# A change to a kernel

A Trainium2 kernel in raw Bass. Each change is traced through the code before it is run; then its result is given, and at the end why.

## The inputs

From the reference program:

~~~python
D_MODEL = 1024
BATCH = 1
SEQ = 256
DEPTH = 2
N_META = 16
BLOCK = 128
PAD = BLOCK - N_META
MLA_HEADS = 8
MLA_NOPE = 64
MLA_ROPE = 32
MLA_QK = MLA_NOPE + MLA_ROPE
MLA_V = 64
Q_LORA = 384
KV_LORA = 256
ROPE_BASE = 10000.0
FOX_HEADS = 8
FOX_DIM = 64
CONV_WIDTH = 3
D_FF = 4 * D_MODEL
EPS = 1e-6
NEG = -1e30
N_EVEN = (DEPTH + 1) // 2
N_ODD = DEPTH // 2
ATTN_SPLITS = (Q_LORA, KV_LORA, MLA_ROPE, FOX_HEADS * FOX_DIM, FOX_HEADS * FOX_DIM, FOX_HEADS * FOX_DIM, FOX_HEADS)
ATTN_IN = Q_LORA + KV_LORA + MLA_ROPE + 3 * FOX_HEADS * FOX_DIM + FOX_HEADS
MIX_OUT = MLA_HEADS * MLA_V + FOX_HEADS * FOX_DIM
N_MIXERS = 2
N_ATTN_LAYERS = (DEPTH + 1) // 2
N_MLSTM_LAYERS = DEPTH // 2
DA_HEADS = 8
DA_HEAD_DIM = 64
DA_V_DIM = 2 * DA_HEAD_DIM
DA_PROJ = 3 * DA_HEADS * 2 * DA_HEAD_DIM
Q_BLOCK = 128
REL_BUCKETS = 32
REL_MAX_DIST = 128
ML_HEADS = 4
ML_V_DIM = D_MODEL // ML_HEADS
ML_QK_DIM = ML_V_DIM // 2
ML_CHUNK = 64
CONV_WIDTH_2 = 4
D_FF_2 = 4 * D_MODEL
def setup_inputs(seed=0):
    out = dict(first_inputs(seed))
    for name, value in second_inputs(seed + 1).items():
        if name != "x":
            out[name + "_2"] = value
    return out
def setup_inputs(seed=0):
    import zlib
    import numpy as np
    out = dict(_drawn_inputs(seed))
    spreads = {}
    factors = {'g_mix': 3.331,
     'g_mlp': 3.057,
     'g_cq': 8.0,
     'g_ckv': 8.0,
     'g_q_mla': 8.0,
     'g_k_mla': 8.0,
     'g_q_fox': 8.0,
     'g_k_fox': 8.0,
     'b_forget': 64.0,
     'attn_lambda_q1_2': 200.0,
     'attn_lambda_k1_2': 3.395,
     'attn_lambda_q2_2': 23.208,
     'mlstm_norm_2': 13.216,
     'mlstm_b_i_2': 200.0,
     'mlstm_conv_b_2': 200.0,
     'mlstm_head_norm_2': 128.321,
     'rel_bias_2': 4.664,
     'attn_norm_2': 8.0,
     'attn_lambda_k2_2': 8.0,
     'attn_subln_2': 8.0,
     'mlp_norm_2': 8.0,
     'mlstm_conv_w_2': 4.613}
    for name, (base, spread) in spreads.items():
        noise = np.random.default_rng([zlib.crc32(name.encode()), seed]).standard_normal(out[name].shape)
        drawn = base * np.exp(spread * noise) if base else spread * noise
        out[name] = __import__('jax').numpy.asarray(drawn.astype(out[name].dtype))
    for name, factor in factors.items():
        out[name] = (out[name] * factor).astype(out[name].dtype)
    return out
~~~

## The kernel

This version passes the check below. Parts that the changes do not touch are left out, as marked.

~~~python
from contextlib import ExitStack
import concourse.bass as bass
from concourse import mybir
F32 = mybir.dt.float32
F32R = mybir.dt.float32r
ALU = mybir.AluOpType
ACT = mybir.ActivationFunctionType
P = 128
D = 1024
KB = D // P
N_META, SEQ = 16, 256
T = N_META + SEQ
HALO = N_META - 2
# ... lines 14 to 21 left out
HEADS = 8
NOPE, ROPE, QK, DV = 64, 32, 96, 64
Q_LORA, KV_LORA = 384, 256
CQB, CKVB = Q_LORA // P, KV_LORA // P
FOX = 64
# ... lines 27 to 29 left out
S = SEQ
TS = S // P
BUCKETS = 32
# ... lines 33 to 37 left out
RING = 4
# ... lines 39 to 50 left out
def shape_constants():
# ... lines 52 to 60 left out
    onehot = np.zeros((BUCKETS + 1, 3 * P), f)
# ... lines 62 to 107 left out
VEC_B = [("attn_norm_2", 8, P), ("attn_subln_2", 1, P), ("mlstm_norm_2", 8, P), ("mlstm_conv_w_2", 32, P),
         ("mlstm_conv_b_2", 8, P), ("mlstm_head_norm_2", 8, P), ("mlp_norm_2", 16, P), ("final_norm_2", 8, P),
         ("mlstm_b_i_2", 1, ML_HEADS), ("mlstm_b_f_2", 1, ML_HEADS)]
def rows_of(vecs):
    at, n = {}, 0
    for name, r, _ in vecs:
        at[name] = n
        n += r
    return at, n
def build(nc, d, out):
    blocks, base = plan()
    n_blocks = len(blocks)
    B = {k: v[0] for k, v in base.items()}
    G = {k: v[1] for k, v in base.items()}
    last_block = {}
    for b, (_, g, _) in enumerate(blocks):
# ... lines 124 to 132 left out
    row_b, nb = rows_of(VEC_B)
    FULL, HALOED, LAST = (0, T), (HALO, T - HALO), (N_META, S)
# ... lines 135 to 140 left out
    with ExitStack() as ctx:
        D_KEYS = 6
        HALF, O_ACT = D // 2, 384
        def sb(name, shape, dt=F32, at=ctx):
            return at.enter_context(nc.sbuf_tensor(name, shape, dt))
        def sem(name):
            return ctx.enter_context(nc.semaphore(name))
        PS = ctx.enter_context(nc.psum_tensor("PS", [P, 8, 512], F32))
        raw = [sb(f"raw{i}", [P, 2 * D]) for i in range(RAW)]
        whi = [sb(f"whi{i}", [P, D], F32R) for i in range(RING)]
        wlo = [sb(f"wlo{i}", [P, D], F32R) for i in range(RING)]
        h = sb("h", [P, KB * T])
        x2, y2 = sb("x2", [P, KB * 2 * T], F32R), sb("y2", [P, KB * 2 * T], F32R)
        xh, xl, yh, yl = (x2, 0), (x2, T), (y2, 0), (y2, T)
        ident, ones = sb("ident", [P, P]), sb("ones", [P, P])
        vrow_a, vrow_b = sb("vrow_a", [na, P]), sb("vrow_b", [nb, P])
        vec_a, vec_b = sb("vec_a", [P, na]), sb("vec_b", [P, nb])
        eps = sb("eps", [P, 2])
        lnv, rstd, rstd2 = sb("lnv", [P, T]), sb("rstd", [P, T]), sb("rstd2", [P, T])
# ... lines 160 to 165 stand in the diff
        rel_many = nc.dram_tensor("rel_many", (P, HEADS * 3 * P), F32, kind="Internal").ap()
        with ExitStack() as s:
            hid2 = sb("hid2", [P, FB * 2 * (T - HALO)], F32R, s)
            hh, hl = (hid2, 0), (hid2, 1)
            h_tok, o_gain, o_sq = sb("h_tok", [P, TS, D], F32, s), sb("o_gain", [P, D], F32, s), sb("o_sq", [P, HALF], F32, s)
            o_tok, o_out = h[:, 0:TS * D].rearrange("p (a d) -> p a d", a=TS), h_tok
            o_sums, o_st = sb("o_sums", [P, TS, 2], F32, s), sb("o_st", [P, 6, TS], F32, s)
        N_Z = 8
# ... lines 174 to 180 stand in the diff
            az = sb("az", [P, N_Z, NT * TQ], F32, s)
            asq, ars = sb("asq", [P, 4, T], F32, s), sb("ars", [P, 4, T], F32, s)
            c2 = sb("c2", [P, (CQB + CKVB) * 2 * T], F32R, s)
            ch, cl = (c2, 0), (c2, T)
            vtok, otok = sb("vtok", [TQ, NT, 2 * HEADS * DV], F32, s), sb("otok", [TQ, 2, NT, P], F32, s)
# ... lines 186 to 206 left out
        with ExitStack() as s:
            mz = sb("mz", [P, 2 * KB * S], F32, s)
            mqk, mt1 = sb("mqk", [P, KB * S], F32, s), sb("mt1", [P, KB * S], F32, s)
            mvt = sb("mvt", [P, TS, D], F32, s)
# ... lines 211 to 213 left out
            m_cut = sb("m_cut", [P, S], F32, s)
            m_e, m_p = sb("m_e", [P, 2, TS, S], F32, s), sb("m_p", [P, 2, TS, S], F32, s)
# ... lines 216 to 222 stand in the diff
            hsq_ready hss hln hrs hnorm vt_t vt_ev
            a_s a_max a_exp a_t a_pt a_o a_half a_on a_ot cc_w0 cc_acc cc_y
            d_rt d_rtok d_zero d_hi d_lo d_s d_max d_exp d_ratio d_first d_prob d_t d_pt d_o d_osq d_ss d_ln d_rs d_res lam_dot lam_exp lam_done
            ms_done mg_zero m_scaled mq_first mq_conv mq_conv_odd mq_odd_step mq_log mq_arg mq_exp mq_done ms_log ms_arg mg_abs mg_ln mg_rows mg_t mg_u
            m_arg m_w m_causal m_s m_pr m_nd m_abs m_dmax m_rden m_hn m_hsq m_ss m_ln m_rs m_out""".split()
        Z = {n: sem(n) for n in names}
        w_hi, w_lo, w_used, psum_read = Z["w_hi"], Z["w_lo"], Z["w_used"], Z["psum_read"]
# ... lines 230 to 265 left out
        def at(buf, n, tok):
            if isinstance(buf, tuple):
                return buf[0][:, bass.ds(n * (2 * T) + (buf[1] + tok[0]), tok[1])]
            return buf[:, bass.ds(n * T + tok[0], tok[1])]
# ... lines 270 to 287 left out
        def gain(n, k):
            which, col = GAIN[n]
            return (vec_a if which == "a" else vec_b)[:, bass.ds(k + col, 1)]
        def va(name, k=0, lo=0, hi=P):
            return vec_a[lo:hi, row_a[name] + k:row_a[name] + k + 1]
        def vb(name, k=0, lo=0, hi=P):
            return vec_b[lo:hi, row_b[name] + k:row_b[name] + k + 1]
        def f32(ap):
            return ap.bitcast(F32)
        def kpn(w):
            return w.rearrange("(k p) n -> p k n", p=P)
        def bank(stage, o):
            if stage == "d_in":
# ... lines 301 to 311 stand in the diff
        QK_AT = (0, 2, 3, 1, 7, 9, 8, 10)
        QK_POOL = (2, 4, 7)
# ... lines 314 to 319 left out
        S_AT = (11, 14, 17, 20)
        D_AT = (13, 16, 19, 22)
# ... lines 322 to 328 stand in the diff
        LATENT = {13: 4, 15: 2, 16: 3, 17: 0, 18: 1}
        LATENT_SQ = (act_r[:, 0, :], act_r[:, 1, :], act_s[:, 0, :], act_s[:, 1, :], tmp[:, 0, :])
# ... lines 331 to 369 left out
        def _(sp):
            def load(g, src, i=0, width=2 * P, kbs=KB):
                if g >= RAW:
                    sp.wait_ge(w_lo, i + (last_block[g - RAW] + 1))
                dst = raw[g % RAW][:, 0:kbs * width].rearrange("p (k c) -> p k c", k=kbs)
                sp.dma_start(dst, src).then_inc(raw_ready[g % RAW], 16)
# ... lines 376 to 378 left out
            def mlp(m):
                with sp.Fori(0, FB // 8) as i:
                    for jj in range(4):
                        load(G[f"up{m}"] + jj, kpn(UPW[m])[:, :, bass.ds(i * D + jj * 2 * P, 2 * P)], i * 8)
                if m == 3:
                    for g in range(16):
                        rows = slice(g % 8 * HALF, (g % 8 + 1) * HALF)
                        load(G["dn3"] + g, kpn(DNW[m][rows, :])[:, :, o_cols(g // 8)], width=4 * P, kbs=4)
                    return
                with sp.Fori(0, 2) as i:
                    for jj in range(8):
                        ng, kc = jj // 4, jj % 4
# ... lines 391 to 400 stand in the diff
            load(G["a_flog"], kpn(wa)[:, :, COL_FLOG:COL_FLOG + HEADS], width=HEADS)
            linear("a_rest", wa, [fv, fq + half, fk + half, fv + half, 4 * P, 2 * P, 0])
# ... lines 403 to 423 left out
            for a in range(TS):
                sp.wait_ge(Z["out_right"], a + 1)
                sp.dma_start(out[0, a * P:(a + 1) * P, O_ACT:D], o_out[:, a, O_ACT:D]).then_inc(Z["out_sent"], 16)
            sp.wait_ge(Z["out_sent"], 2 * 16 * TS)
        @block.scalar
        def _(act):
            A = nc.scalar.activation
            def split_hi(b, i=0, per=8):
                if b >= n_blocks:
                    return
                g = blocks[b][1]
                act.wait_ge(raw_ready[g % RAW], i * (16 * (per // 2 // RAW)) + 16 * (g // RAW + 1))
                if b >= RING:
                    act.wait_ge(w_used, i * per + (b - RING + 1))
                A(part_view(whi, b), raw_view(b), ACT.Copy).then_inc(w_hi, 1)
            def split_hi_half(b, half):
                if half == 0:
                    g = blocks[b][1]
                    act.wait_ge(raw_ready[g % RAW], 16 * (g // RAW + 1))
                    act.wait_ge(w_used, b - RING + 1)
                ins = A(half_view(part_view(whi, b), half), half_view(raw_view(b), half), ACT.Copy)
                if half:
                    ins.then_inc(w_hi, 1)
            def rms(idx, dst, width, count, done, upto):
                act.wait_ge(Z["norm_mm"], idx + 1)
                A(lnv[:, 0:count], PS[:, MISC, 0:count], ACT.Ln, bias=eps[:, 0:1], scale=1.0 / width).then_inc(Z["norm_ln"], 1)
                act.wait_ge(Z["norm_ln"], idx + 1)
                A(dst[:, 0:count], lnv[:, 0:count], ACT.Exp, scale=-0.5).then_inc(done, 1)
# ... lines 452 to 457 left out
            def square(n, k, tok):
                act.wait_ge(Z["acc_ready"], 9 * n + k)
                A(sq[:, k % 2, 0:tok[1]], at(h, k, tok), ACT.Square).then_inc(Z["sq_ready"], 1)
            def residual(n, k, tok, ready, i=0, squared=True):
                kk = i * 4 + k
                act.wait_ge(ready[0], i * 4 + ready[1])
                hold(i)
                A(at(xh, kk, tok), at(h, kk, tok), ACT.Copy, scale=gain(n, kk)).then_inc(Z["x_hi"], 1)
                if not squared:
                    return
                if 9 * n + k > 1:
                    act.wait_ge(Z["acc_ready"], i * 4 + (9 * n + k))
                    hold(i)
                A(sq[:, k % 2, 0:tok[1]], at(h, kk, tok), ACT.Square).then_inc(Z["sq_ready"], 1)
# ... lines 472 to 477 left out
            def mlp(m, tok):
                up, dn, c0 = f"up{m}", f"dn{m}", FB * m
                def up_blocks(i):
                    for j in range(8):
                        if m:
# ... lines 483 to 485 left out
                            A(act_r[:, j % 2, 0:S], tmp[:, j % 2, 0:S], ACT.Relu).then_inc(Z["relu_done"], 1)
                            act.wait_ge(Z["relu_done"], i * 8 + (c0 - FB + j + 1))
                        else:
                            act.wait_ge(w_used, i * 8 + (B[up] + j + 1))
                            act.wait_ge(Z["hid_sq"], i * 8 + (c0 + j + 1))
                            A(act_r[:, j % 2, 0:tok[1]], PS[:, bank(up, j), 0:tok[1]], ACT.Relu).then_inc(psum_read, 1)
                            act.wait_ge(psum_read, i * 8 + (O[up] + j + 1))
                            split_hi(B[up] + j + RING + (8 * i if isinstance(i, int) else 0), 0 if isinstance(i, int) else i, 8)
                        A(hid(hh, i * 8 + j, tok[1]), act_r[:, j % 2, 0:tok[1]], ACT.Square).then_inc(Z["hid_hi"], 1)
# ... lines 495 to 506 left out
                with act.Fori(0, 2) as i:
                    for j in range(16):
                        if j < 15:
                            split_hi(B[dn] + j + RING, i, 16)
                        if j % 8 >= 6:
                            o = 2 * (j // 8) + j % 8 - 6
                            residual(2 * m + 2, o, tok, (Z["h_ready"], 8 * m + o + 1), i)
                    split_hi(B[dn] + 15 + RING, i, 16)
            def out_square(c, a):
                act.wait_ge(Z["out_y"], TS * c + a + 1)
                if 2 * c + a:
                    act.wait_ge(Z["out_sq"], TS * c + a)
# ... lines 519 to 537 stand in the diff
            act.dma_start(rope[QK:P, :], d["c_sin"]).then_inc(Z["mask_in"], 16)
            norm(0, FULL)
            def fox_square(u):
# ... lines 541 to 543 left out
                A(asq[:, u % 4, :], a_z(z_in(FOX_J[u]))[:, 0:T], ACT.Square).then_inc(Z["hsq_ready"], 1)
            def mla_square(v):
                rows = QK if v % 4 < 2 else NOPE
                if v % 2:
                    act.wait_ge(w_used, B["a_uq0"] + v // 2 + 1)
                else:
                    act.wait_ge(Z["a_half"], v // 2 + 1)
                A(asq[0:rows, v % 4, :], PS[0:rows, a_bank(O["a_uk"] + v), 0:T], ACT.Square).then_inc(Z["hsq_ready"], 1)
            def head_rstd(u):
# ... lines 553 to 556 left out
                A(ars[:, u % 4, :], PS[:, MISC, 0:T], ACT.Ln, bias=eps[:, 0:1] if fox else 0.0,
                  scale=1.0 / FOX if fox else 1.0 / QK).then_inc(Z["hln"], 1)
                act.wait_ge(Z["hln"], u + 1)
                A(ars[:, u % 4, :], ars[:, u % 4, :], ACT.Exp, scale=-0.5).then_inc(Z["hrs"], 1)
# ... lines 561 to 564 left out
            def a_exp(n):
# ... lines 566 to 569 left out
                A(a_e[0:rows, n % 3, 0:w], a_sm[0:rows, n % 2, 0:w], ACT.Exp, bias=a_st[0:rows, 1, n:n + 1], scale=-1.0,
                  accum_out=a_st[0:rows, 2, n:n + 1]).then_inc(Z["a_exp"], 1)
            for j in range(A_LEAD):
                if 6 <= j:
                    head_rstd(j - 6)
# ... lines 575 to 581 stand in the diff
                    a_values((j - 8) // 2)
                if j == 5:
                    act.wait_ge(Z["fg_abs"], 1)
                    A(fgate[:, 2, :], fgate[:, 1, :], ACT.Exp, scale=-1.0).then_inc(Z["fg_ln"], 1)
# ... lines 586 to 592 left out
            for n in range(-1, N_A + 3):
# ... lines 594 to 598 left out
                if n >= 8 and (n - 8) % (2 * NT) == 0:
                    p = (n - 8) // (2 * NT)
                    act.wait_ge(Z["a_ot"], p + 1)
                    A(at(yh, (p + 4) % 8, FULL), PS[:, SIDE, 0:T], ACT.Copy).then_inc(Z["y_hi"], 1)
# ... lines 603 to 610 left out
                if 2 <= n <= 12 and n % 2 == 0:
                    act.wait_ge(psum_read, j + 1)
                    if j in LATENT:
# ... lines 614 to 619 stand in the diff
                if n == 10:
                    act.wait_ge(Z["c_row"], 2)
                    A(lnv[:, :], rstd2[:, :], ACT.Ln).then_inc(Z["c_ln"], 1)
                    act.wait_ge(Z["c_ln"], 1)
                    A(lnv[:, :], lnv[:, :], ACT.Exp, scale=-0.5).then_inc(Z["c_ln"], 1)
                if 0 <= n - 16 < N_MLA:
                    head_rstd(HEADS + n - 16)
            for q in range(KB):
                residual(1, q, HALOED, (psum_read, O["a_om"] + q + 1), squared=q < 4)
# ... lines 629 to 635 left out
            act.wait_ge(Z["rel_out"], 16)
            act.dma_start(rel_many, bass.AP(rel_dram.tensor, 0, [[0, P], [1, HEADS * 3 * P]])).then_inc(Z["rel_spread"], 16)
            norm(2, HALOED)
            for j in range(3 * KB):
                f = j % KB
                split_hi(B["c_in"] + j + RING)
                if KB <= j < 2 * KB:
                    act.wait_ge(psum_read, O["c_in"] + j + 1)
                    A(cy[:, f, :], gg[:, f, 0:S], ACT.Copy, scale=va("conv_w", f)).then_inc(Z["cc_w0"], 1)
                if j >= 2 * KB:
                    act.wait_ge(Z["cs_ready"], f + 1)
                    A(at(yh, f, LAST), cs[:, f % 2, :], ACT.Copy).then_inc(Z["y_hi"], 1)
            out_proj("c_out", 3, LAST)
            mlp(1, LAST)
            act.wait_ge(w_used, B["d_in"])
            act.wait_ge(Z["rel_spread"], 16)
            act.dma_start(dbias[:, :, :], bass.AP(rel_many.tensor, P - 1, [[HEADS * 3 * P - 1, P], [3 * P, HEADS], [1, S]]))\
                .then_inc(Z["bias_in"], 16)
# ... lines 654 to 661 left out
            def d_weigh(n):
# ... lines 663 to 665 left out
                A(d_a[:, n % 2, 0:P * (n % TS + 1)], d_map(d_e, n, 0), ACT.Copy, scale=d_st[:, 4, 2 * n:2 * n + 1]).then_inc(Z["d_first"], 1)
            def d_prob_t(n):
                w = P * (n % TS + 1)
                act.wait_ge(Z["d_t"], n + 1)
                A(d_tile_t(n), PS[:, D_T_BANK, 0:w], ACT.Copy).then_inc(Z["d_pt"], 1)
            def d_square(hd):
# ... lines 672 to 674 left out
                A(d_sq[:, hd % 2, :], PS[:, O_BANK[hd], 0:S], ACT.Square).then_inc(Z["d_osq"], 1)
            def d_rstd(hd):
# ... lines 677 to 679 left out
                A(d_rs[:, hd % 2, :], PS[:, MISC, 0:S], ACT.Ln, bias=lam[:, 7:8], scale=1.0 / P).then_inc(Z["d_ln"], 1)
                act.wait_ge(Z["d_ln"], hd + 1)
                A(d_rs[:, hd % 2, :], d_rs[:, hd % 2, :], ACT.Exp, scale=-0.5).then_inc(Z["d_rs"], 1)
            def d_rstd_last():
# ... lines 684 to 688 left out
                A(d_rs[:, :, :], d_rs[:, :, :], ACT.Exp, scale=-0.5).then_inc(Z["d_rs"], 1)
            def d_y_hi(hd):
                act.wait_ge(Z["d_res"], hd + 1)
                A(at(yh, hd, LAST), d_o[:, hd % 2, :], ACT.Copy).then_inc(Z["y_hi"], 1)
# ... lines 693 to 751 left out
            def m_read_values(hd):
# ... lines 753 to 755 left out
                for a in range(TS):
                    A(mvt[:, a, hd * ML_V:(hd + 1) * ML_V], PS[:, bank("m_in", V_LAST[hd] - 1 + a), 0:ML_V], ACT.Copy,
                      scale=m_rt[:, a:a + 1]).then_inc(Z["m_vread"], 1)
# ... lines 759 to 809 left out
                    act.dma_start(m_row[:, 0, :, :], bass.AP(row_dram.tensor, 0, [[0, P], [S, 2], [1, S]])).then_inc(Z["row_in"], 16)
# ... lines 811 to 860 left out
            act.dma_start(o_gain[:, :], bass.AP(d["v_rows_b"].tensor, row_b["final_norm_2"] * P, [[0, P], [1, D]]))\
# ... lines 862 to 876 left out
        def _(dve):
# ... lines 878 to 885 left out
            def stt(o, a, s, b, op0, op1):
                return V.scalar_tensor_tensor(out=o, in0=a, scalar=s, in1=b, op0=op0, op1=op1)
# ... lines 888 to 899 left out
            def split_lo(b, i=0, per=8):
                if b >= n_blocks:
                    return
                dve.wait_ge(w_hi, i * per + (b + 1))
                V.tensor_tensor(part_view(wlo, b), raw_view(b), f32(part_view(whi, b)), ALU.subtract).then_inc(w_lo, 1)
# ... lines 905 to 910 left out
            def low_part(n, k, tok, i=0):
                kk = i * 4 + k
                dve.wait_ge(Z["x_hi"], i * 4 + (8 * n + k + 1))
                stt(at(xl, kk, tok), at(h, kk, tok), gain(n, kk), f32(at(xh, kk, tok)), ALU.mult, ALU.subtract)\
                    .then_inc(Z["x_ready"], 1)
# ... lines 916 to 931 left out
            def mlp(m, tok):
                up, dn, c0 = f"up{m}", f"dn{m}", FB * m
                def up_blocks(i):
                    def hid_low(j):
                        dve.wait_ge(Z["hid_hi"], i * 8 + (c0 + j + 1))
                        dve.wait_ge(Z["hid_sq"], i * 8 + (2 + c0 + j + 1))
                        V.tensor_tensor(hid(hl, i * 8 + j, tok[1]), act_s[:, j % 2, 0:tok[1]],
                                        f32(hid(hh, i * 8 + j, tok[1])), ALU.subtract).then_inc(Z["hid_ready"], 1)
                    for j in range(8):
                        if m:
                            dve.wait_ge(w_used, i * 8 + (B[up] + j + 1))
# ... lines 943 to 955 left out
                if m == 3:
                    for j in range(FB):
# ... lines 958 to 971 left out
                        if j == 20:
                            dve.wait_ge(Z["out_sq"], 2)
                            V.tensor_scalar(o_st[:, 1, :], o_sums[:, :, 0], 1.0 / D, EPS, ALU.mult, ALU.add).then_inc(Z["out_base"], 1)
# ... lines 975 to 977 left out
                with dve.Fori(0, 2) as i:
                    for j in range(16):
                        o = 2 * (j // 8) + j % 8 - 6
                        if j % 8 >= 6:
                            dve.wait_ge(w_used, i * 16 + (B[dn] + j + 1))
# ... lines 983 to 1006 left out
            def out_tile(c, a):
                if c == 0:
                    dve.wait_ge(w_used, B["dn3"] + 16)
                else:
                    dve.wait_ge(Z["out_sum"], a + 1)
                stt(o_tok[:, a, o_cols(c)], PS[:, o_bank(c, a), :], o_st[:, 0, a:a + 1], h_tok[:, a, o_cols(c)], ALU.mult, ALU.add)\
# ... lines 1013 to 1015 left out
                mul(o_out[:, a, o_cols(c)], o_tok[:, a, o_cols(c)], o_gain[:, o_cols(c)]).then_inc(Z["out_g"], 1)
            V.memset(eps[:, 0:1], EPS).then_inc(Z["const_set"], 1)
# ... lines 1018 to 1041 stand in the diff
                                       scalar=0.0, op0=ALU.mult, op1=ALU.add, accum_out=lam[:, n:n + 1]).then_inc(Z["lam_dot"], 1)
# ... lines 1043 to 1049 stand in the diff
            step(V.tensor_scalar(gqs[:, 1:2], va("g_q_mla"), float(QK) ** -0.5, None, ALU.mult))
            def fox_norm(u):
# ... lines 1052 to 1054 left out
                for e in range(2):
                    half = slice(FOX * e, FOX * e + FOX)
                    ins = stt((aq, ak)[k][0:FOX, 2 * a + e, :], z[half, 0:T], gqs[half, 2 * k:2 * k + 1], ars[half, u % 4, :],
# ... lines 1058 to 1068 left out
            def mla_read(v):
# ... lines 1070 to 1079 left out
                mul(a_z(z_mla(v))[:, 0:T], PS[:, a_bank(O["a_uk"] + v), 0:T], (gq if v % 4 < 2 else gkv)[:, :]).then_inc(psum_read, 1)
            def latent_low(j):
# ... lines 1082 to 1084 left out
                stt(at(cl, c, FULL), a_z(z_in(j))[:, 0:T], g, f32(at(ch, c, FULL)), ALU.mult, ALU.subtract).then_inc(Z["c_lo"], 1)
            def a_read(j):
                bk = a_bank(j)
                dve.wait_ge(w_used, B["a_in"] + j + 1)
                if j in (13, 15):
                    dve.wait_ge(Z["vt_t"], (j - 11) // 2)
                elif j >= 9 and j != 14:
                    dve.wait_ge(Z["hnorm"], j - 8 if j < A_LEAD else j - 11)
# ... lines 1093 to 1098 left out
            def a_max(n):
# ... lines 1100 to 1103 left out
                V.tensor_tensor_reduce(out=a_sm[0:rows, n % 2, 0:w], in0=PS[0:rows, 2 + n % 2, 0:w],
                                       in1=amask[0:rows, (NT - 1) * TQ - t0:(NT - 1) * TQ - t0 + w], scale=-1.0, scalar=-3 * NEG,
                                       op0=ALU.add, op1=ALU.min, accum_out=a_st[0:rows, 1, n:n + 1]).then_inc(Z["a_max"], 1)
            for j in range(A_LEAD):
                if j == A_LEAD - 1:
# ... lines 1109 to 1115 stand in the diff
                    step(V.tensor_scalar(fgate[:, 0, :], fgate[:, 0, :], va("b_forget", 0, 0, HEADS), None, ALU.add))
                    stt(fgate[:, 1, :], fgate[:, 0, :], -1.0, fgate[:, 0, :], ALU.mult, ALU.max).then_inc(Z["fg_abs"], 1)
                if j == 6:
                    dve.wait_ge(Z["fg_ln"], 2)
                    step(stt(fgate[:, 1, :], fgate[:, 0, :], 0.0, fgate[:, 2, :], ALU.min, ALU.subtract))
# ... lines 1121 to 1126 left out
                if j == 10:
                    dve.wait_ge(Z["mask_in"], 48)
# ... lines 1129 to 1139 left out
            def a_scale(hd):
# ... lines 1141 to 1146 left out
                V.tensor_tensor(otok[:, p % 2, :, DV * (hd % 2):DV * (hd % 2) + DV],
                                PS[0:TQ, A_O_BANK, 0:NT * DV].rearrange("p (i c) -> p i c", i=NT),
                                a_st[:, 3, part].unsqueeze(2).broadcast_to((TQ, NT, DV)), ALU.mult).then_inc(Z["a_on"], 1)
            def add_out(stage, q, n_half):
                if q % 2:
                    dve.wait_ge(w_used, B[stage] + q // 2 + 1)
# ... lines 1153 to 1480 left out
                    V.tensor_copy(m_rt[:, :], PS[:, MISC, 0:TS]).then_inc(Z["m_rtok"], 1)
# ... lines 1482 to 1514 left out
            for a in range(TS):
# ... lines 1516 to 1519 left out
                V.tensor_scalar(u, o_sums[:, a, 1:2], -0.5 / D, o_st[:, 2, a:a + 1], ALU.mult, ALU.add).then_inc(Z["out_u"], 1)
                dve.wait_ge(Z["out_u"], a + 1)
                dve.wait_ge(Z["out_ln"], 2 * a + 2)
                stt(t, r, u, r, ALU.mult, ALU.mult).then_inc(Z["out_rs"], 1)
                dve.wait_ge(Z["out_rs"], 2 * a + 1)
                stt(r, t, 1.5, r, ALU.add, ALU.mult).then_inc(Z["out_rs"], 1)
                dve.wait_ge(Z["out_rs"], 2 * a + 2)
                dve.wait_ge(Z["out_g"], TS + a + 1)
                V.tensor_scalar(o_out[:, a, O_ACT:D], o_out[:, a, O_ACT:D], r, None, ALU.mult).then_inc(Z["out_right"], 1)
        @block.gpsimd
        def _(pool):
            Gp = nc.gpsimd
            def sums(n, count, loop=False):
                if n >= 1:
                    pool.wait_ge(Z["norm_mm"], n - 1 + 1)
                Gp.memset(acc[:, 0:count], 0.0).then_inc(Z["acc_ready"], 1)
                def add(k, i=0):
                    if n in (3, 5, 7) and k < KB - 1:
                        pool.wait_ge(w_used, B[("c_out", "d_out", "m_out")[n // 2 - 1]] + k + 2)
                        pool.wait_ge(Z["x_ready"], 8 * n + k + 1)
                    elif n in (2, 4, 6) and k < 3:
                        pool.wait_ge(w_used, i * 16 + (B[f"dn{n // 2 - 1}"] + (8, 15, 16)[k]))
                    pool.wait_ge(Z["sq_ready"], i * 4 + (8 * n + k + 1))
                    pool.wait_ge(Z["acc_ready"], i * 4 + (9 * n + k + 1))
                    Gp.tensor_tensor(acc[:, 0:count], acc[:, 0:count], sq[:, k % 2, 0:count], ALU.add).then_inc(Z["acc_ready"], 1)
# ... lines 1545 to 1551 left out
            def squares(m, count):
                up = f"up{m}"
                with pool.Fori(0, FB // 8) as i:
                    for j in range(8):
# ... lines 1556 to 1560 left out
                        Gp.tensor_tensor(act_s[:, j % 2, 0:count], act_r[:, j % 2, 0:count], act_r[:, j % 2, 0:count], ALU.mult)\
                            .then_inc(Z["hid_sq"], 1)
            for n in range(2):
                Gp.memset(act_s[:, n, :], 0.0).then_inc(Z["hid_sq"], 1)
# ... lines 1565 to 1572 stand in the diff
            Gp.memset(bd[:, :], 0.0).then_inc(Z["pool_set"], 1)
            for e in range(2):
# ... lines 1575 to 1593 left out
            for m in (1, 2, 3):
# ... lines 1595 to 1598 left out
                if m == 1:
                    pool.wait_ge(w_used, B["d_in"])
# ... lines 1601 to 1640 left out
        def _(pe):
            mm = nc.tensor.matmul
            def product(b, k, cols, xs_hi, xs_lo, dst, first, last):
                whi_b, wlo_b = cols(whi[b % RING], k), cols(wlo[b % RING], k)
                mm(dst, whi_b, xs_hi, start=first, stop=False)
                mm(dst, whi_b, xs_lo, start=False, stop=False)
                return mm(dst, wlo_b, xs_hi, start=False, stop=last)
# ... lines 1648 to 1650 left out
            def std_cols(buf, k):
                return std(buf[:, :])[:, k, :]
            def free_bank(stage, o, i=0):
                back = 3 if stage == "d_in" or stage == "d_out" and o < 3 else PSR
                if stage == "m_in" and o >= PSR:
                    j = o - PSR
                    if j in V_LAST or j + 1 in V_LAST:
                        hd = (V_LAST.index(j) if j in V_LAST else V_LAST.index(j + 1))
                        pe.wait_ge(Z["m_vread"], TS * hd + 1 + (j in V_LAST))
# ... lines 1660 to 1663 left out
            def linear(stage, j, xhi, xlo, tok, ready=None, i=0, o=None, pair=False):
# ... lines 1665 to 1667 left out
                pe.wait_ge(w_lo, i + (b + 1))
# ... lines 1669 to 1677 left out
                last.then_inc(w_used, 1)
            def linear_first(stage, xhi, xlo, tok, ready, i=0, late=1):
                order = ready[1]
                for some in (order[:-late], order[-late:]):
                    for j in range(2):
                        b = B[stage] + j
                        if some[0] is order[0]:
                            free_bank(stage, j, i)
                            pe.wait_ge(w_lo, i + (b + 1))
# ... lines 1687 to 1691 left out
                        if some[-1] is order[-1]:
                            last.then_inc(w_used, 1)
            def x_blocks(n):
                return Z["x_ready"], [(k, 8 * n + k + 1) for k in range(KB)]
            def norm(n, count, src=None):
# ... lines 1697 to 1699 left out
                pe.wait_ge(Z["acc_ready"], 9 * n + 9)
                if idx >= 1:
                    pe.wait_ge(Z["norm_read"], idx)
                mm(PS[:, MISC, 0:count], ones[:, :], acc[:, 0:count], start=True, stop=True).then_inc(Z["norm_mm"], 1)
# ... lines 1704 to 1712 left out
            def mlp(m, tok):
# ... lines 1714 to 1722 left out
                with pe.Fori(0, 2) as i:
                    for j in range(16):
# ... lines 1725 to 1728 left out
                        pe.wait_ge(w_lo, i * 16 + (b + 1))
                        pe.wait_ge(Z["hid_ready"], 2 + FB * m + KB * (kc + 1))
                        for k in range(KB):
                            kk = kc * KB + k
                            if m:
                                last = paired(b, k, hid(hh, kk, S), both_hid(kk, S), PS[:, bank(dn, o), :], kk == 0, kk == FB - 1)
                            else:
# ... lines 1736 to 1759 stand in the diff
                    pe.wait_ge(psum_read, o - back + 1)
            def a_block(j, ks):
                b = B["a_in"] + j
                if ks[0] == 0:
# ... lines 1764 to 1771 stand in the diff
            def a_up(v):
                o, b = O["a_uk"] + v, B["a_uq0"] + v // 2
                kbs, first = (CQB, 0) if v % 4 < 2 else (CKVB, CQB)
                a_free(o)
                pe.wait_ge(w_lo, b + 1)
                pe.wait_ge(Z["c_lo"], 5)
                for k in range(kbs):
                    last = product(b, k, half_cols(v), at(ch, first + k, FULL), at(cl, first + k, FULL), PS[:, a_bank(o), 0:T],
                                   k == 0, k == kbs - 1)
                last.then_inc(w_used if v % 2 else Z["a_half"], 1)
            def a_part(stage, q, ks):
                o, b = O[stage] + q, B[stage] + q // 2
                if ks[0] == 0:
                    a_free(o)
                    pe.wait_ge(w_lo, b + 1)
# ... lines 1787 to 1791 left out
                if ks[-1] == 3:
                    last.then_inc(w_used if q % 2 else Z["a_half"], 1)
# ... lines 1794 to 1853 left out
            def a_output(n):
# ... lines 1855 to 1860 left out
                for k in range(i + 1):
                    keys = tiles96()[k][1]
                    last = mm(PS[0:TQ, A_O_BANK, i * DV:(i + 1) * DV], a_pT[0:keys, n % 2, k * TQ:(k + 1) * TQ],
                              vtok[0:keys, k, hd * DV:(hd + 1) * DV], start=(k == 0), stop=(k == i))
                last.then_inc(Z["a_o"], 1)
            def a_join(p):
# ... lines 1867 to 1869 left out
                if p >= 1:
                    pe.wait_ge(Z["y_ready"], p)
# ... lines 1872 to 1883 stand in the diff
                if j in (7, 9):
                    a_values((j - 7) // 2)
            for n in range(N_A + 2):
# ... lines 1887 to 1896 left out
                if n == 5:
                    pe.wait_ge(Z["c_sq"], 2)
                    pe.wait_ge(Z["hln"], HEADS)
                    mm(PS[:, MISC, 0:T], ones[NOPE:QK, :], kpe[NOPE:QK, 2, :], start=True, stop=True).then_inc(Z["c_sum"], 1)
# ... lines 1901 to 1935 left out
            def d_values_in(j):
                b = B["d_in"] + j
                half = 0 if j + 1 in D_V_AT else 1
                pe.wait_ge(w_lo, b + 1)
# ... lines 1940 to 1951 left out
                last.then_inc(w_used, 1)
# ... lines 1953 to 2212 left out
~~~

## The check

Each version is built for the chip and then run in the instruction-level simulator with its race detector on. The run must end, and the outputs must be finite and agree with the reference within bounds. A version can fail by a data race, a semaphore race, a deadlock, NaN or inf, wrong values, a read of memory that it has not written, or a refusal by the build. The simulator fills memory that was never written with NaN and refuses most reads of bytes that still belong to an earlier tile.

## Change 1, to the kernel above

~~~diff
--- before.py
+++ after.py
@@ -160,6 +160,7 @@
         sq, acc = sb("sq", [P, 2, T]), sb("acc", [P, T])
         act_r, act_s = sb("act_r", [P, 2, T]), sb("act_s", [P, 2, T])
         tmp = sb("tmp", [P, 2, T])
+        rel_rows = act_r[0:HEADS, :, :].rearrange("p a t -> p (a t)")[:, 0:3 * P]
         lam = sb("lam", [P, 12])
         rel_dram = nc.dram_tensor("rel_dram", (HEADS, 3 * P), F32, kind="Internal").ap()
         row_dram = nc.dram_tensor("row_dram", (ML_HEADS, 2, S), F32, kind="Internal").ap()
@@ -174,7 +175,6 @@
         with ExitStack() as s:
             x_tok, meta_tok = sb("x_tok", [P, TS, D], F32, s), sb("meta_tok", [N_META, D], F32, s)
             onehot, rel = sb("onehot", [BUCKETS + 1, 3 * P], F32, s), sb("rel", [BUCKETS + 1, HEADS], F32, s)
-            rel_rows = sb("rel_rows", [HEADS, 3 * P], F32, s)
             lam_in, lam_tmp = sb("lam_in", [P, 4, DV], F32, s), sb("lam_tmp", [P, 2, DV], F32, s)
         with ExitStack() as s:
             aq, ak = sb("aq", [P, HEADS, T], F32, s), sb("ak", [P, HEADS, T], F32, s)
@@ -216,7 +216,7 @@
             m_h, m_sq = sb("m_h", [P, 2, 2, S], F32, s), sb("m_sq", [P, 2, S], F32, s)
             m_d, m_rs = sb("m_d", [P, 2, S], F32, s), sb("m_rs", [P, 2, S], F32, s)
         raw_ready = [sem(f"raw_ready{i}") for i in range(RAW)]
-        names = """w_hi w_lo w_used psum_read const_in vec_in x_in lam_in_s rel_in rel_out mask_in rel_spread bias_in m_rt_mm m_rtok m_vread row_out row_in rows_in
+        names = """w_hi w_lo w_used psum_read const_in vec_in x_in lam_in_s x_right rel_in rel_mm rel_read rel_out mask_in rel_spread bias_in m_rt_mm m_rtok m_vread row_out row_in rows_in
             relu_done dn_scaled out_half cs_ready const_set pool_set pro_t pro_ev h_ready x_hi x_ready sq_ready acc_ready norm_mm norm_ln norm_read rstd_ready
             y_hi y_ready hid_hi hid_sq hid_ready dve_step out_gain_in out_rt out_r2 out_tr out_sum out_y out_g out_sq out_base out_ln out_u out_rs out_left out_right out_sent
             c_hi c_lo c_sq c_sum c_row c_ln gq_set fg_abs fg_ln fg_rows fg_sent
@@ -301,11 +301,16 @@
                 return o % 3
             return (O[stage] + o + 1) % PSR
         def a_bank(o):
+            if o in (4, 5):
+                return o + 2
             return (o + 1) % PSR if o < A_LEAD or o >= O["a_om"] else (o + 1) % 2
+        def x_bank(k):
+            return (k + 1) % 8
         N_A = 2 * HEADS * NT
         N_D = HEADS * TS
         M_BLOCKS = 3 * KB + 1
         M_TAIL = 3
+        WARM = 24
         M_GATE = 4
         M_LAST = 22
         M_Z = (0, 1, 4, 5, None, 16, 17, 2, 3, 6, 7, 18, 19, 8, 9, 20, 21, 10, 11, 22, 23, 12, 13, 14, 15)
@@ -322,7 +327,7 @@
         G_AT = (16, 20)
         L_AT = (13, 14, 17, 19, 21)
         og = mz[:, KB * S:2 * KB * S]
-        N_PRO = 3
+        N_PRO = 2
         A_LEAD = 13
         T_BANK, A_O_BANK, SIDE = 5, 6, 7
         FOX_J = (0, 1, 2, 3, 7, 8, 9, 10)
@@ -391,10 +396,9 @@
                         w = kpn(DNW[m][kc * D:(kc + 1) * D, :])
                         load(G[f"dn{m}"] + jj, w[:, :, bass.ds(i * (4 * P) + ng * 2 * P, 2 * P)], i * 16)
             wa = d["w_in_attn"][0]
-            sp.dma_start(x_tok[:, :, :], d["x"][0].rearrange("(a p) n -> p a n", p=P)).then_inc(Z["x_in"], 16)
-            sp.dma_start(meta_tok[:, :], d["meta_tokens"]).then_inc(Z["x_in"], 16)
-            sp.dma_start(vrow_a[:, :], d["v_rows_a"]).then_inc(Z["vec_in"], 16)
-            sp.dma_start(vrow_b[:, :], d["v_rows_b"]).then_inc(Z["vec_in"], 16)
+            x_rows = d["x"][0].rearrange("(a p) n -> p a n", p=P)
+            sp.dma_start(x_tok[:, :, 0:HALF], x_rows[:, :, 0:HALF]).then_inc(Z["x_in"], 16)
+            sp.dma_start(x_tok[:, :, HALF:D], x_rows[:, :, HALF:D]).then_inc(Z["x_right"], 16)
             half = HEADS * FOX // 2
             fq, fk, fv = (COL_FQ + n * HEADS * FOX for n in range(3))
             linear("a_in", wa, [fq, fk])
@@ -519,19 +523,40 @@
                 A(o_sq[:, :], o_tok[:, a, o_cols(c)], ACT.Square, accum_out=o_sums[:, a, c:c + 1]).then_inc(Z["out_sq"], 1)
             nc.scalar.preload_act_table_set("natural_log_exp_and_others")
             act.dma_start(ident[:, :], d["c_ident"]).then_inc(Z["const_in"], 16)
+            act.dma_start(vrow_a[:, :], d["v_rows_a"]).then_inc(Z["vec_in"], 16)
+            act.dma_start(meta_tok[:, :], d["meta_tokens"]).then_inc(Z["x_in"], 16)
+            act.dma_start(vrow_b[:, :], d["v_rows_b"]).then_inc(Z["vec_in"], 16)
             act.dma_start(onehot[:, :], d["c_onehot"]).then_inc(Z["rel_in"], 16)
             act.dma_start(rel[0:BUCKETS, :], d["rel_bias_2"]).then_inc(Z["rel_in"], 16)
             for n, name in enumerate(("attn_lambda_q1_2", "attn_lambda_k1_2", "attn_lambda_q2_2", "attn_lambda_k2_2")):
                 act.dma_start(lam_in[:, n, :], bass.AP(d[name].tensor, 0, [[0, P], [1, DV]])).then_inc(Z["lam_in_s"], 16)
-            for k in range(KB):
-                residual(0, k, FULL, (Z["pro_ev"], N_PRO + k + 1))
-                if k == 2:
-                    split_hi(0)
-            for b in range(1, RING):
+            def x_high(k):
+                act.wait_ge(Z["pro_t"], N_PRO + k + 1)
+                A(at(xh, k, FULL), PS[:, x_bank(k), 0:T], ACT.Copy, scale=gain(0, k)).then_inc(Z["x_hi"], 1)
+            def x_square(k):
+                act.wait_ge(Z["pro_ev"], N_PRO + k + 1)
+                if k > 1:
+                    act.wait_ge(Z["acc_ready"], k)
+                A(sq[:, k % 2, 0:T], at(h, k, FULL), ACT.Square).then_inc(Z["sq_ready"], 1)
+            act.wait_ge(Z["pro_ev"], 1)
+            for k in range(KB // 2):
+                x_high(k)
+            split_hi(0)
+            split_hi(1)
+            for k in range(KB // 2, KB):
+                x_high(k)
+            split_hi(2)
+            for k in range(KB // 2):
+                x_square(k)
+            split_hi(3)
+            for k in range(KB // 2, KB):
+                x_square(k)
+            for b in (4, 5):
                 split_hi(b)
             act.wait_ge(Z["lam_dot"], 2)
             A(lam[:, 2:4], lam[:, 0:2], ACT.Exp).then_inc(Z["lam_exp"], 1)
-            act.dma_start(rel_dram, rel_rows[:, :]).then_inc(Z["rel_out"], 16)
+            act.wait_ge(Z["rel_read"], 1)
+            act.dma_start(rel_dram, rel_rows).then_inc(Z["rel_out"], 16)
             act.wait_ge(Z["pro_t"], N_PRO + KB)
             act.dma_start(amask[:, :], d["c_mask"]).then_inc(Z["mask_in"], 16)
             act.dma_start(rope[NOPE:QK, :], d["c_cos"]).then_inc(Z["mask_in"], 16)
@@ -575,7 +600,8 @@
                 if j == A_LEAD - 1:
                     act.wait_ge(Z["pool_set"], 10)
                     a_exp(0)
-                split_hi(B["a_in"] + j + RING)
+                if j >= 2:
+                    split_hi(B["a_in"] + j + RING)
                 if j in FOX_J:
                     fox_square(FOX_J.index(j))
                 if j in (8, 10):
@@ -614,6 +640,7 @@
                         c = LATENT[j]
                         g = va("g_cq", c) if c < CQB else va("g_ckv", c - CQB)
                         A(at(ch, c, FULL), a_z(z_in(j))[:, 0:T], ACT.Copy, scale=g).then_inc(Z["c_hi"], 1)
+                        act.wait_ge(Z["rel_out"], 16)
                         A(LATENT_SQ[c], a_z(z_in(j))[:, 0:T], ACT.Square).then_inc(Z["c_sq"], 1)
                     else:
                         A(kpe[NOPE:QK, 2, :], kpe[NOPE:QK, 0, :], ACT.Square).then_inc(Z["c_sq"], 1)
@@ -1018,24 +1045,39 @@
             V.memset(eps[:, 1:2], 1e-37).then_inc(Z["const_set"], 1)
             V.memset(ones[:, :], 1.0).then_inc(Z["const_set"], 1)
             V.memset(rel[BUCKETS:BUCKETS + 1, :], NEG).then_inc(Z["const_set"], 1)
+            dve.wait_ge(Z["const_set"], 4)
+            V.tensor_copy(wlo[RING - 1][:, 0:2 * P].rearrange("p (a c) -> p a c", a=2), ones[:, :].unsqueeze(1).broadcast_to((P, 2, P)))\
+                .then_inc(Z["const_set"], 1)
             for n in range(2):
                 V.memset(tmp[:, n, :], 0.0).then_inc(Z["hid_ready"], 1)
+            def x_low(k):
+                dve.wait_ge(Z["x_hi"], k + 1)
+                stt(at(xl, k, FULL), PS[:, x_bank(k), 0:T], gain(0, k), f32(at(xh, k, FULL)), ALU.mult, ALU.subtract)\
+                    .then_inc(Z["x_ready"], 1)
+            def x_copy(k):
+                dve.wait_ge(Z["x_hi"], k + 1)
+                V.tensor_copy(at(h, k, FULL), PS[:, x_bank(k), 0:T]).then_inc(Z["pro_ev"], 1)
             dve.wait_ge(Z["pro_t"], 1)
             V.tensor_copy(vec_a[:, :], PS[:, 0, 0:na]).then_inc(Z["pro_ev"], 1)
             dve.wait_ge(Z["pro_t"], 2)
-            V.tensor_copy(vec_b[:, :], PS[:, 1, 0:nb]).then_inc(Z["pro_ev"], 1)
-            dve.wait_ge(Z["pro_t"], 3)
-            V.tensor_scalar(rel_rows[:, :], PS[0:HEADS, 2, 0:3 * P], float(DV) ** 0.5, None, ALU.mult).then_inc(Z["pro_ev"], 1)
-            for k in range(KB):
-                dve.wait_ge(Z["pro_t"], N_PRO + k + 1)
-                V.tensor_copy(at(h, k, FULL), PS[:, 4 + k % 4, 0:T]).then_inc(Z["pro_ev"], 1)
-                if k >= 1:
-                    low_part(0, k - 1, FULL)
-                if k == 3:
-                    split_lo(0)
-            low_part(0, KB - 1, FULL)
-            for b in range(1, RING):
+            V.tensor_copy(vec_b[:, :], PS[:, 0, P:P + nb]).then_inc(Z["pro_ev"], 1)
+            dve.wait_ge(Z["pro_ev"], 1)
+            for k in range(KB // 2):
+                x_low(k)
+            x_copy(0)
+            split_lo(0)
+            x_copy(1)
+            split_lo(1)
+            for k in range(KB // 2, KB):
+                x_low(k)
+            x_copy(2)
+            split_lo(2)
+            for k in range(3, KB):
+                x_copy(k)
+            for b in (3, 4, 5):
                 split_lo(b)
+            dve.wait_ge(Z["rel_mm"], 1)
+            V.tensor_scalar(rel_rows, PS[0:HEADS, 5, 0:3 * P], float(DV) ** 0.5, None, ALU.mult).then_inc(Z["rel_read"], 1)
             dve.wait_ge(Z["lam_in_s"], 64)
             for n in range(2):
                 V.tensor_tensor_reduce(out=lam_tmp[:, n, :], in0=lam_in[:, 2 * n, :], in1=lam_in[:, 2 * n + 1, :], scale=1.0,
@@ -1043,7 +1085,6 @@
             dve.wait_ge(Z["lam_dot"], 2)
             norm(0, FULL)
             dve.wait_ge(Z["pro_t"], N_PRO + KB)
-            dve.wait_ge(Z["rel_out"], 16)
             for lo in (0, FOX):
                 V.tensor_scalar(gqs[lo:lo + FOX, 0:1], va("g_q_fox", 0, 0, FOX), float(FOX) ** -0.5, None, ALU.mult)
                 V.tensor_scalar(gqs[lo:lo + FOX, 2:3], va("g_k_fox", 0, 0, FOX), 1.0, None, ALU.mult)
@@ -1109,7 +1150,7 @@
                     dve.wait_ge(Z["pool_set"], 10)
                     a_max(0)
                 a_read(j)
-                if j < A_LEAD - 1:
+                if 2 <= j < A_LEAD - 1:
                     split_lo(B["a_in"] + j + RING)
                 if j == 4:
                     dve.wait_ge(psum_read, O["a_in"] + 5)
@@ -1565,8 +1606,9 @@
             sums(0, T)
             pool.wait_ge(Z["pro_t"], N_PRO + KB)
             pool.wait_ge(Z["acc_ready"], 9)
+            pool.wait_ge(Z["rel_mm"], 1)
             Gp.memset(aq[FOX:FOX + 2, :, :], 1.0).then_inc(Z["pool_set"], 1)
-            pool.wait_ge(Z["rel_out"], 16)
+            pool.wait_ge(Z["lam_dot"], 2)
             pool.wait_ge(Z["pool_set"], 1)
             Gp.memset(ak[FOX:FOX + 2, :, :], 1.0).then_inc(Z["pool_set"], 1)
             pool.wait_ge(Z["pool_set"], 2)
@@ -1736,24 +1778,29 @@
                                 last = product(b, k, std_cols, hid(hh, kk, tok[1]), hid(hl, kk, tok[1]),
                                                PS[:, bank(dn, o), 0:tok[1]], kk == 0, kk == FB - 1)
                         last.then_inc(w_used, 1)
+            pe.wait_ge(Z["const_set"], 5)
+            for _ in range(WARM):
+                mm(PS[:, 7, 0:2 * P], wlo[RING - 1][:, 0:P], wlo[RING - 1][:, 0:2 * P], start=True, stop=True)
             pe.wait_ge(Z["const_in"], 16)
-            pe.wait_ge(Z["const_set"], 4)
             pe.wait_ge(Z["vec_in"], 32)
             nc.tensor.transpose(PS[:, 0, 0:na], vrow_a[:, :], ident[0:na, 0:na]).then_inc(Z["pro_t"], 1)
-            nc.tensor.transpose(PS[:, 1, 0:nb], vrow_b[:, :], ident[0:nb, 0:nb]).then_inc(Z["pro_t"], 1)
-            pe.wait_ge(Z["rel_in"], 32)
-            mm(PS[0:HEADS, 2, 0:3 * P], rel[:, :], onehot[:, :], start=True, stop=True).then_inc(Z["pro_t"], 1)
+            nc.tensor.transpose(PS[:, 0, P:P + nb], vrow_b[:, :], ident[0:nb, 0:nb]).then_inc(Z["pro_t"], 1)
             pe.wait_ge(Z["x_in"], 32)
             for k in range(KB):
                 cols = slice(k * P, (k + 1) * P)
-                if k >= 4:
-                    pe.wait_ge(Z["pro_ev"], N_PRO + k - 3)
-                nc.tensor.transpose(PS[:, 4 + k % 4, 0:N_META], meta_tok[:, cols], ident[0:N_META, 0:N_META])
+                if k == KB // 2:
+                    pe.wait_ge(Z["x_right"], 16)
+                if k == KB - 1:
+                    pe.wait_ge(Z["pro_ev"], N_PRO)
+                nc.tensor.transpose(PS[:, x_bank(k), 0:N_META], meta_tok[:, cols], ident[0:N_META, 0:N_META])
                 for a in range(TS):
-                    last = nc.tensor.transpose(PS[:, 4 + k % 4, N_META + a * P:N_META + (a + 1) * P], x_tok[:, a, cols], ident[:, :])
+                    last = nc.tensor.transpose(PS[:, x_bank(k), N_META + a * P:N_META + (a + 1) * P], x_tok[:, a, cols], ident[:, :])
                 last.then_inc(Z["pro_t"], 1)
             def a_free(o):
                 back = PSR if o < A_LEAD or o >= O["a_om"] + 4 else 2
+                if o < 6:
+                    pe.wait_ge(Z["pro_ev"], N_PRO + (1, 2, 3, 8, 6, 7)[o])
+                    return
                 if 2 <= o - O["a_om"] < 4:
                     pe.wait_ge(Z["a_max"], N_A - 3 + o - O["a_om"])
                 elif o >= back:
@@ -1764,8 +1811,6 @@
                     a_free(j)
                     pe.wait_ge(w_lo, b + 1)
                 for k in ks:
-                    if j == 0:
-                        pe.wait_ge(Z["x_ready"], k + 1)
                     last = product(b, k, std_cols, at(xh, k, FULL), at(xl, k, FULL), PS[:, a_bank(j), 0:T], k == 0, k == KB - 1)
                 if ks[-1] == KB - 1:
                     last.then_inc(w_used, 1)
@@ -1872,12 +1917,29 @@
                 for i, (t0, rows) in enumerate(tiles96()):
                     last = nc.tensor.transpose(PS[:, SIDE, t0:t0 + rows], otok[0:rows, p % 2, i, :], ident[0:rows, 0:rows])
                 last.then_inc(Z["a_ot"], 1)
-            for j in range(A_LEAD):
+            for j in range(2):
+                a_free(j)
+            for some in (range(KB // 2), range(KB // 2, KB)):
+                for j in range(2):
+                    if some[0] == 0:
+                        pe.wait_ge(w_lo, B["a_in"] + j + 1)
+                    for k in some:
+                        if j == 0:
+                            pe.wait_ge(Z["x_ready"], k + 1)
+                        last = product(B["a_in"] + j, k, std_cols, at(xh, k, FULL), at(xl, k, FULL), PS[:, a_bank(j), 0:T],
+                                       k == 0, k == KB - 1)
+                    if some[-1] == KB - 1:
+                        last.then_inc(w_used, 1)
+            for j in range(2, A_LEAD):
                 if j == A_LEAD - 1:
                     pe.wait_ge(Z["fg_sent"], 32)
                     a_scores(0)
                 a_block(j, range(KB))
-                if j == 1:
+                if j == 2:
+                    pe.wait_ge(Z["pro_ev"], N_PRO + 5)
+                    pe.wait_ge(Z["rel_in"], 32)
+                    mm(PS[0:HEADS, 5, 0:3 * P], rel[:, :], onehot[:, :], start=True, stop=True).then_inc(Z["rel_mm"], 1)
+                if j == 3:
                     norm(0, T)
                 if j >= 5:
                     head_sums(j - 5)
~~~

### Trace

1. Hunks in order.
   - `rel_rows` becomes a view of `act_r[0:8]` (384 of 544 columns), and its own tensor goes.
   - New semaphores are `x_right`, `rel_mm` and `rel_read`.
   - `a_bank(4)` and `a_bank(5)` become 6 and 7; `x_bank(k) = (k+1) % 8`; `WARM = 24`; `N_PRO` goes from 3 to 2.
   - SP loads `x` in two halves. ACT loads `vrow_a`, `meta_tok` and `vrow_b`.
   - ACT replaces `residual(0,..)` by `x_high` and `x_square`, moves `split_hi` 0..5 ahead, waits `rel_read`, and waits `rel_out` before `LATENT_SQ`.
   - DVE fills `wlo[3]` with ones, copies both vector tables out of bank 0, and runs `x_low`/`x_copy`. The `rel` read moves later and a `rel_out` wait goes.
   - Pool waits change. PE gets the warm matmuls, both vector transposes into bank 0, the new x banks, the `a_free` table, blocks 0 and 1 interleaved, and later `rel` and norm matmuls.

2. Region reuse. In bytes per partition: `x_tok` 0..8192, `meta_tok` ..12288, `onehot` ..13824, `rel` ..13856, `lam_in` ..14880, `lam_tmp` ..15392. On the same base, `aq` is 0..8704 and `ak` 8704..17408. Could the Pool memset of `aq` or `ak` hit live data? `aq` covers only `x_tok` and part of `meta_tok`, guarded by `pool.wait_ge(Z["pro_t"], N_PRO + KB)`. `ak` covers the rest, guarded by `rel_mm >= 1` and `lam_dot >= 2`. DVE has itself waited on `rel_mm`. The ACT DMAs of masks follow `rel_read`. This closes, and the dropped `rel_out` wait on DVE guarded a buffer no longer in this region.

3. `rel_rows` in `act_r`. DVE writes it before `rel_read`, and the DMA waits `rel_read`. The next visible writer is `LATENT_SQ`, and the added `act.wait_ge(Z["rel_out"], 16)` precedes it. Rows 0..7 are written in full before the DMA reads them.

4. Warm matmuls. DVE waits `const_set >= 4`, then writes ones to F32R `wlo[3]` and raises the count to 5. PE waits 5. Output is `PS[:, 7, 0:256]`, inside one bank. `split_lo(3)` rewrites `wlo[3]` after `x_copy(7)`, which follows transposes issued after the warm matmuls; the Trainium skill states that matmuls complete in program order. `x_bank(6)` = 7 is overwritten later by PE itself. This closes.

5. Loads. `x_in` collects 16 from SP and 16 from ACT, and PE waits 32, the full sum. `vec_in` collects 32. `x_right` has one DMA, waited for at k = 4, where column 512 is first needed. Closed.

6. x banks: k = 0 gives 1, k = 3 gives 4, k = 6 gives 7, k = 7 gives 0. ACT `x_high(k)` waits `pro_t >= k+3`. DVE `x_low(k)` and `x_copy(k)` wait `x_hi >= k+1`, so ACT and DVE never read one bank together. At k = 7 PE waits `pro_ev >= 2`, both vector copies, before reusing bank 0. `gain(0,k)` is read by ACT after `pro_ev >= 1` and by DVE after the same wait. `x_low` has a single PSUM operand, which is legal.

7. Freeing banks for the blocks. `a_free(o)` waits `pro_ev >= 2 + (1,2,3,8,6,7)[o]`. Blocks 0, 1, 2 take banks 1, 2, 3, holding x 0, 1, 2. Entry 8 for o = 3 names x 7, hence bank 0, so `(3+1) % PSR` is 0 and PSR is 4. Blocks 4 and 5 take banks 6 and 7, holding x 5 and x 6. Block 6 takes bank 3 and waits `psum_read >= 3`, so block 2 has been read. Block 8 takes bank 1 and waits `psum_read >= 5`. The `rel` product in bank 5 waits `pro_ev >= 7`, which is `x_copy(4)`, whose bank is 5. Norm comes after block 3, when all copies are done, so any x bank that MISC names is free. All agree.

8. Deadlock. Can ACT, DVE and PE wait in a ring?
   - PE transposes need `pro_ev >= 2`.
   - DVE `split_lo(0)` needs `w_hi >= 1`, raised after `x_high(3)`. `split_lo(2)` needs `w_hi >= 3`, raised after `x_high(7)`. `split_lo(3)` needs ACT past `x_square(3)`, which needs `x_copy(3)`, earlier on DVE, and Pool adds that need `sq_ready` only.
   - `split_hi(4)` needs `w_used >= 1`: block 0 needs `x_ready` 8 and `w_lo` 1, both already available.
   - `rel_mm` follows block 2 (`w_lo >= 3`). DVE's norm follows `rel_read`, ACT's norm follows `lam_dot` and `rel_read`, and PE's norm follows block 3. There is no ring.

   Loop starts at `j >= 2` resume with block 6 on both ACT and DVE, so each of blocks 4 and 5 is split exactly once.

9. Counts. `x_hi`, `x_ready` and `sq_ready` still get 8 each. `pro_ev` reaches 10, and `pro_t` 10 = `N_PRO + KB`. `x_square(k)` waits `acc_ready >= k`, so at k = 2 add(0) has released its `sq` slot. Closed.

10. The two vector transposes. PE issues
    `nc.tensor.transpose(PS[:, 0, 0:na], ...).then_inc(Z["pro_t"], 1)` and directly after it
    `nc.tensor.transpose(PS[:, 0, P:P + nb], ...).then_inc(Z["pro_t"], 1)`.
    DVE does `dve.wait_ge(Z["pro_t"], 1)` and then `V.tensor_copy(vec_a[:, :], PS[:, 0, 0:na])`. Is the second PE write ordered against that read? The wait for 1 is met by the first transpose alone. PE has no wait between its two transposes; `vec_in >= 32` was taken before both. Therefore the write of bank 0 columns 128..218 and the DVE read of bank 0 columns 0..na-1 are unordered. Bytes are disjoint, since `na` is at most 128 as a partition count. The banks are the same, and so are the quadrants, since all 128 partitions take part. Before the change the second result went to bank 1, so no shared bank existed.

11. Does disjointness save it? The Trainium skill's PSUM page says two engines on one bank and quadrant collide even at different columns, that the hardware does not arbitrate, and that the guard must go by bank, not address. The second copy waits `pro_t >= 2` and is clean; only the first copy is exposed. The check counts a bank conflict as a data race.

12. Weighing. Regions, counts, bank recycling and wait rings close. What remains is the bank 0 overlap in step 10, met in the first instructions and ordered by nothing. The doubt is whether the simulator orders PSUM by bank or only by bytes; by bytes alone nothing fails. The forecast is a PSUM bank conflict between the `vrow_b` transpose and the `vec_a` copy.

Verdict before the run: it fails with a data race (chance of passing: 35 in 100).

### Result

The version failed with a data race.

~~~text
PsumBankConflict: PSUM bank conflict (core 0): DVE READ(PS) and the earlier PE WRITE(PS) both use PSUM bank 0, partitions 0-31, and nothing orders them: the earlier instruction is PE instruction #26 and engine DVE is only synchronized with PE instructions through #25.
Prior Instruction I-8276 :  PE Matmult out=[dt.float32@PS_set+128:[[4096, 128], [1, 91]]] in=[dt.float32@ident_set:[[128, 91], [1, 91]], dt.float32@vrow_b_set:[[128, 91], [1, 128]]] start_tensor_calc=True stop_tensor_calc=True is_transpose=True tile_size=(128, 128) tile_position=(0, 0)  update:S[pro_t]++1
Current Instruction I-3823 : DVE TensorCopy wait:S[pro_t]>=1 out=[dt.float32@vec_a_set:[[66, 128], [1, 66]]] in=[dt.float32@PS_set:[[4096, 128], [1, 66]]]  update:S[pro_ev]++1
~~~

## Trying a fix

Step 10 found this. PE instruction #26 is the `vrow_b` transpose (91 columns from 128 of bank 0), and the `vec_a` copy waits only `pro_t` 1, so DVE is synchronized through #25. The copy must wait 2; both results then keep bank 0.

~~~diff
--- before.py
+++ after.py
@@ -1058,7 +1058,6 @@
                 dve.wait_ge(Z["x_hi"], k + 1)
                 V.tensor_copy(at(h, k, FULL), PS[:, x_bank(k), 0:T]).then_inc(Z["pro_ev"], 1)
-            dve.wait_ge(Z["pro_t"], 1)
+            dve.wait_ge(Z["pro_t"], 2)
             V.tensor_copy(vec_a[:, :], PS[:, 0, 0:na]).then_inc(Z["pro_ev"], 1)
-            dve.wait_ge(Z["pro_t"], 2)
             V.tensor_copy(vec_b[:, :], PS[:, 0, P:P + nb]).then_inc(Z["pro_ev"], 1)
             dve.wait_ge(Z["pro_ev"], 1)
~~~

With the wait at 2, both PE writes of bank 0 precede both DVE copies, and the next writer, the transpose for k = 7, waits `pro_ev` 2. No count changes. Neither early transpose needs `pro_ev`, so no wait ring forms. The other x banks are guarded as the trace found. The remaining risk is a second fault hidden behind this early stop, perhaps in left-out lines that use banks 5, 6 or 7 or `act_r`. Chance of passing: 84 in 100.

The patched version passed the check.

The run confirms that the wait for 2 removes the conflict and that the check meets no second fault; the patched version was not run on a chip. The patch cures the fault, because both bank 0 writes end before either read. It gives up only the overlap of the `vec_a` copy with the `vrow_b` transpose, and the rest of the change stands.

## Why change 1 failed

The Trainium skill's PSUM page gives the deciding rule: PSUM is guarded by bank and quadrant, not by address, so disjoint columns do not help. In the kernel before the change the second transpose wrote `PS[:, 1, 0:nb]`, a bank of its own, so the wait for 1 sufficed.

On a chip (not run), the page's measurements say a TensorE write overlapping a VectorE read in one bank and quadrant raises `PSUM_COLLISION`, and the reads mostly return wrong data, so harm is possible whenever the two overlap in time.

The trace in hindsight. The forecast before the first run was right. Step 10 decided it, and step 11 supplied the rule. `na` is 66, within step 10's bound.

Some statements are false or short. Step 9 says "`x_square(k)` waits `acc_ready >= k`"; the code has `if k > 1:` before that wait, so k = 0 and k = 1 do not wait. Its k = 2 case is right. Step 8's list for block 0 is short: in the interleaved loop PE also waits `B["a_in"] + j + 1` on `w_lo` with j = 1, for block 1's first half, before block 0's second half raises `w_used`. DVE raises that count in `split_lo(1)`, before `x_low(4)`, so the step's conclusion stands. The same step says that the Pool adds need `sq_ready` only; each also waits on `acc_ready`, which Pool itself raises earlier in its own order, so no ring forms there.

The result settles step 12's doubt whether the check orders PSUM by bank. The patched version also shows that no other fault stops the check. Step 7 inferred `PSR` from the table and rested partly on `a_read` lines left out, and step 8 rested partly on norm lines left out.

To carry over. When a change moves two PE results with separate semaphore counts into one PSUM bank, check that each PE write is ordered, before or after, against every access by another engine to that bank and quadrant, even where the columns are disjoint. Here that meant making the first reader wait for the second write.
